# A change to a kernel

A Trainium2 kernel in raw Bass. Each change is traced through the code before it is run; then its result is given, and at the end why.

## The inputs

From the reference program:

~~~python
D_MODEL = 1024
BATCH = 1
SEQ = 128
DEPTH = 1
DEC_BATCH = 1
DEC_SEQ = 512
PAST_LEN = 128
GRID_W = 64
SSD_EXPAND = 2
SSD_D_INNER = SSD_EXPAND * D_MODEL
SSD_HEADDIM = 64
SSD_HEADS = SSD_D_INNER // SSD_HEADDIM
SSD_GROUPS = 8
D_STATE = 128
CONV_W = 5
CHUNK = 128
XBC_DIM = SSD_D_INNER + 2 * SSD_GROUPS * D_STATE
N_HEADS = 16
N_KV_HEADS = 4
HEAD_DIM = D_MODEL // N_HEADS
Q_BLOCK = 128
ROPE_THETA = 10000.0
N_KEYS = 128
N_EXPERTS = N_KEYS * N_KEYS
PEER_HEADS = 8
PEER_TOPK = 16
PEER_DQ = 256
TOK_BLOCK = 128
EPS = 1e-6
IN_SIZES = (SSD_D_INNER, XBC_DIM, SSD_HEADS, SSD_HEADS, N_HEADS * HEAD_DIM,
            N_KV_HEADS * HEAD_DIM, N_KV_HEADS * HEAD_DIM, D_MODEL, D_MODEL)
IN_DIM = SSD_D_INNER + XBC_DIM + 2 * SSD_HEADS + N_HEADS * HEAD_DIM + 2 * N_KV_HEADS * HEAD_DIM + 2 * D_MODEL
kernel_name = "hybrid_ssd_gqa_peer_diffusion_step"
~~~

The reference program's inputs, by name, type and shape:

~~~text
x_prompt: float32 [1, 128, 1024]
x_sample: float32 [1, 512, 1024]
cache_k: float32 [1, 1, 128, 4, 64]
cache_v: float32 [1, 1, 128, 4, 64]
state_ssm_fwd: float32 [1, 1, 32, 64, 128]
state_ssm_bwd: float32 [1, 1, 32, 64, 128]
c: float32 [1, 1024]
c_ctx: float32 [1024]
w_ada: float32 [1, 1024, 6144]
b_ada: float32 [1, 6144]
norm1_w: float32 [1, 1024]
norm2_w: float32 [1, 1024]
w_in: float32 [1, 1024, 9792]
conv_w: float32 [1, 5, 4096]
conv_b: float32 [1, 4096]
a_log_f: float32 [1, 32]
a_log_b: float32 [1, 32]
dt_bias_f: float32 [1, 32]
dt_bias_b: float32 [1, 32]
d_skip: float32 [1, 32]
ssd_norm_w: float32 [1, 2048]
w_ssd_out: float32 [1, 2048, 1024]
q_norm_w: float32 [1, 64]
k_norm_w: float32 [1, 64]
w_attn_out: float32 [1, 1024, 1024]
w_o: float32 [1, 1024, 1024]
w_pq: float32 [1, 1024, 2048]
peer_keys: float32 [1, 8, 2, 128, 128]
peer_u: float32 [1, 16384, 1024]
peer_v: float32 [1, 16384, 1024]
final_norm_w: float32 [1024]
~~~

## The kernel

This version passes the check below. Parts that the changes do not touch are left out, as marked.

~~~python
from contextlib import ExitStack
import concourse.bass as bass
from concourse import mybir
F32 = mybir.dt.float32
F32R = mybir.dt.float32r
U32 = mybir.dt.uint32
BF16 = mybir.dt.bfloat16
ALU = mybir.AluOpType
ACT = mybir.ActivationFunctionType
AX = mybir.AxisListType
P = 128
D = 1024
KD = D // P
T = 640
NT = T // P
TH = T // 2
EPS = 1e-6
# ... lines 18 to 25 left out
NTS = 2
TS = NTS * P
# ... lines 28 to 38 left out
N_SO = 8
# ... lines 40 to 51 left out
U_SO = U_ZG + N_ZG
U_O = U_SO + N_SO
# ... lines 54 to 58 left out
def group(t):
    return 0 if t == 0 else 1
class Stream:
    def __init__(self, nc, K):
        self.nc, self.K = nc, K
    def load(self, sp, n, slot):
        K = self.K
# ... lines 66 to 70 left out
        K = self.K
# ... lines 72 to 75 left out
    def lo(self, dve, n, slot):
        K = self.K
        dve.wait_ge(K.w_hi_done, n + 1)
        self.nc.vector.tensor_tensor(K.wlo[slot][:, :], K.raw[slot][:, :], K.whi[slot][:, :].bitcast(F32),
                                     ALU.subtract).then_inc(K.w_lo_done, 1)
# ... lines 81 to 87 left out
def phase_modulate(nc, K, ctx):
    S = Stream(nc, K)
    sem = K.phase_semaphores(ctx)
    sb = lambda n, s, d=F32: ctx.enter_context(nc.sbuf_tensor(n, s, d))
# ... lines 92 to 110 left out
    ps_x = [[quarters(K.bank[b]) for b in pair] for pair in ((0, 1), (2, 3), (4, 7))]
# ... lines 112 to 115 left out
    sq_done = sem("m_sq"); ms_done = sem("m_ms"); rt_done = sem("m_rt"); rstd_done = sem("m_rstd")
    xn_done = sem("m_xn"); xT_done = sem("m_xT"); xT_ev = sem("m_xT_ev"); dt_mm = sem("m_dt_mm"); dt_ev = sem("m_dt_ev"); hf_done = sem("m_hf"); hhi_done = sem("m_hhi"); hlo_done = sem("m_hlo")
# ... lines 118 to 153 left out
    def _(act):
# ... lines 155 to 160 left out
        for t in range(NT):
            if t:
                act.wait_ge(sq_done, t)
            nc.scalar.activation(sq, xt[:, t, :], ACT.Square, accum_out=ssq[:, t:t + 1]).then_inc(sq_done, 1)
        act.wait_ge(ms_done, 1)
        nc.scalar.activation(rstd[:, :], ssq[:, :], ACT.Sqrt).then_inc(rt_done, 1)
        for t in range(NT):
            for h in range(2):
                act.wait_ge(xT_done, 2 * t + h + 1)
                nc.scalar.activation(xT[:, 4 * h:4 * h + 4, t * P:(t + 1) * P], ps_x[t % 3][h][:, :, :], ACT.Copy).then_inc(xT_ev, 1)
# ... lines 171 to 178 left out
        for kd in range(KD):
            for g, cols in ((group(0), slice(0, P)), (group(1), slice(P, T))):
                nc.scalar.activation(xT[:, kd, cols], xT[:, kd, cols], ACT.Identity, scale=K.mul1[:, kd, g:g + 1],
                                     bias=K.add1[:, kd, g:g + 1]).then_inc(hf_done, 1)
# ... lines 183 to 188 left out
    def _(dve):
        K.enter(dve)
        def split(kd):
            dve.wait_ge(hf_done, 2 * kd + 2)
            nc.vector.tensor_copy(K.hT[0][:, kd, :], xT[:, kd, :]).then_inc(hhi_done, 1)
            dve.wait_ge(hhi_done, kd + 1)
            nc.vector.tensor_tensor(K.hT[1][:, kd, :], xT[:, kd, :], K.hT[0][:, kd, :].bitcast(F32), ALU.subtract).then_inc(hlo_done, 1)
        nc.vector.memset(ps_row[:, :], 0.0).then_inc(row_zero, 1)
        dve.wait_ge(sq_done, NT)
        nc.vector.tensor_scalar(ssq[:, :], ssq[:, :], 1.0 / D, EPS, ALU.mult, ALU.add).then_inc(ms_done, 1)
        dve.wait_ge(rt_done, 1)
        nc.vector.reciprocal(rstd[:, :], rstd[:, :]).then_inc(rstd_done, 1)
        dve.wait_ge(rstd_done, 1)
        for t in range(NT):
            nc.vector.tensor_scalar(xt[:, t, :], xt[:, t, :], rstd[:, t:t + 1], None, ALU.mult).then_inc(xn_done, 1)
# ... lines 204 to 217 left out
        nc.vector.tensor_tensor(dtwl[:, :], dtw[:, :], dtwh[:, :].bitcast(F32), ALU.subtract).then_inc(dtw_lo, 1)
        S.lo(dve, 0, 0)
        for kd in range(KD):
# ... lines 221 to 223 left out
    K.x_turned, K.ada_taken, K.steps_split, K.steps_moved, K.lows_done = xT_done, ada_used, dtw_lo, dt_ev, hlo_done
    K.steps_mm, K.masks_made = dt_mm, iota_done
    @block.tensor
    def _(pe):
        K.enter(pe)
        pe.sem_inc(K.hilo_free, 2)
        def transposes(t):
            pe.wait_ge(xn_done, t + 1)
            for h in range(2):
                if t >= 3:
                    pe.wait_ge(xT_ev, 2 * (t - 3) + h + 1)
                for k in range(4):
                    kd = 4 * h + k
# ... lines 237 to 261 left out
        for kd in range(KD):
            pe.wait_ge(hlo_done, kd + 1)
# ... lines 264 to 273 left out
def phase_tokens(nc, K, ctx):
    S = Stream(nc, K)
    sem = K.phase_semaphores(ctx)
    sb = lambda n, s, d=F32: ctx.enter_context(nc.sbuf_tensor(n, s, d))
    PAIRS = N_TOK // 2
    QH, KH = 8, NKV
    PARTS = (3, 4, 2, 5)
# ... lines 281 to 286 left out
    bias = sb("dt_bias", [P, 64]); nega = sb("nega", [P, 64])
# ... lines 288 to 295 left out
    ss = [sb(f"q_ss{i}", [P, QH]) for i in range(2)]
# ... lines 297 to 302 left out
    mm_done = sem("t_mm"); sq_done = sem("t_sq"); ms_done = sem("t_ms"); rt_done = sem("t_rt"); x_read = sem("t_x_read")
    v_done = sem("t_v"); src_done = sem("t_src"); ck_done = sem("t_ck"); k0_done = sem("t_k0"); tr_done = sem("t_tr"); tr_ev = sem("t_tr_ev")
# ... lines 305 to 325 left out
    def _(sp):
# ... lines 327 to 339 left out
        sp.dma_start(bias[:, 0:32], bc(K.dt_bias_f)).then_inc(par_in, 16)
        sp.dma_start(bias[:, 32:64], bc(K.dt_bias_b)).then_inc(par_in, 16)
# ... lines 342 to 351 left out
        for j in range(4):
            for i, part in enumerate((2, 5)):
                sp.dma_start(b_row[32 * j:32 * j + 2, i * UC:(i + 1) * UC],
                             K.b_ada[:, part * D + j * UC:part * D + (j + 1) * UC].partition_broadcast(2).rearrange("a o d -> a (o d)")).then_inc(brow_in, 16)
# ... lines 356 to 369 left out
        for j in range(4):
            for i in range(2):
                sp.dma_start(K.gates[0:2, i * D + j * UC:i * D + (j + 1) * UC], b_row[32 * j:32 * j + 2, i * UC:(i + 1) * UC]).then_inc(g_out, 16)
# ... lines 373 to 378 left out
    def _(pool):
# ... lines 380 to 383 left out
        for n, w in enumerate((wq, wk)):
            for f in range(2):
                part = w[:, :].rearrange("p (a f d) -> p a f d", a=2, f=2)[:, :, f, :].unsqueeze(1).to_broadcast([P, 4, 2, 16])
# ... lines 387 to 392 left out
    def _(act):
        K.enter(act)
        def square(i, t):
            act.wait_ge(mm_done, NT * i + t + 1)
            n = (QH if i < 2 else KH) * HD
            nc.scalar.activation(sq[t % 2][:, 0:n], ps[t][:, 0:n], ACT.Square).then_inc(sq_done, 1)
            if i == 2:
                nc.scalar.activation(K.vals[:, t, :], ps[t][:, n:2 * UC], ACT.Copy).then_inc(v_done, 1)
        def root(i, t):
            c = NT * i + t
            act.wait_ge(ms_done, c + 1)
            n = QH if i < 2 else KH
            nc.scalar.activation(ss[c % 2][:, 0:n], ss[c % 2][:, 0:n], ACT.Sqrt).then_inc(rt_done, 1)
        def evacuate(g):
            n = turn[g]
            act.wait_ge(tr_done, n + 1)
# ... lines 409 to 418 left out
        nc.scalar.activation(ex[:, :, :], ax[:, :, :], ACT.Exp, scale=-1.0).then_inc(ex_done, 1)
# ... lines 420 to 454 left out
    def _(dve):
# ... lines 456 to 462 left out
        def normed(i, t):
# ... lines 464 to 467 left out
            dve.wait_ge(sq_done, c + 1)
            link(nc.vector.tensor_reduce(s, heads(sq[t % 2][:, 0:n * HD]), axis=AX.X, op=ALU.add))
            nc.vector.tensor_scalar(s, s, 1.0 / HD, EPS, ALU.mult, ALU.add).then_inc(ms_done, 1)
            dve.wait_ge(rt_done, c + 1)
# ... lines 472 to 477 left out
            if turn[g] >= 3 and g >= 4:
                dve.wait_ge(tr_done, turn[g - 3] + 1)
            kd = o[:, :].rearrange("p (h c d) -> p h c d", h=KH, c=2)
            if t == 0:
# ... lines 482 to 484 left out
                else:
# ... lines 486 to 488 left out
                    nc.vector.tensor_copy(kd[:, :, 1, :], heads(kn0[:, :])).then_inc(src_done, 1)
# ... lines 490 to 504 left out
            if i == 2:
                nc.vector.tensor_copy(kd[:, :, 1, :], kd[:, :, 0, :]).then_inc(src_done, 1)
# ... lines 507 to 535 left out
        for i in range(PAIRS):
# ... lines 537 to 541 left out
            if i == 0:
                dve.wait_ge(small, 32)
                dve.wait_ge(tr_done, turn[COLS] + 1)
# ... lines 545 to 550 left out
                nc.vector.tensor_copy(K.add2[:, :, :], modc[:, 0:8, :]).then_inc(scale_done, 1)
                nc.vector.tensor_scalar(K.mul2[:, :, :], modc[:, 8:16, :], 1.0, None, ALU.add).then_inc(scale_done, 1)
                dve.wait_ge(scale_done, 2)
                for g in range(2):
                    nc.vector.tensor_tensor(K.mul2[:, :, g], K.mul2[:, :, g], n2[:, :], ALU.mult).then_inc(scale_done, 1)
# ... lines 556 to 562 left out
    def _(pe):
# ... lines 564 to 572 left out
        def transposes(g):
# ... lines 574 to 588 left out
            mm.then_inc(tr_done, 1)
# ... lines 590 to 646 left out
def phase_attention(nc, K, ctx):
    S = Stream(nc, K)
    sem = K.phase_semaphores(ctx)
    sb = lambda n, s, d=F32: ctx.enter_context(nc.sbuf_tensor(n, s, d))
    SCALE = float(HD) ** -0.5
    STEPS = [(hp, qt) for hp in range(NH // 2) for qt in range(1, NT)]
    PARTS = [(hp, half) for hp in range(NH // 2) for half in range(2)]
# ... lines 654 to 702 left out
    def _(pe):
# ... lines 704 to 730 left out
        def pv(i):
            hp, half = PARTS[i]
            kv = slice((hp // 2) * HD, (hp // 2 + 1) * HD)
            rows = [slice(64 * e, 64 * e + 64) for e in range(2)]
            pe.wait_ge(ptev, 2 * (4 * hp + 2 * half + 2))
# ... lines 736 to 743 left out
        def piece(p):
            m, half = p // 2, p % 2
# ... lines 746 to 776 left out
    def _(dve):
# ... lines 778 to 788 left out
        def normalise(j, e):
            dve.wait_ge(exp_done, 2 * j + e + 1)
            n = 2 if first(j) else 1
            nc.vector.reciprocal(rc[:, j, e, 0:n], sm[:, j, e, 0:n]).then_inc(rc_done, 1)
# ... lines 793 to 797 left out
        def output(i):
            hp, half = PARTS[i]
            dve.wait_ge(pv_done, i + 1)
            if half == 0:
                nc.vector.tensor_copy(K.QT[:, hp, 0:P], ps_o[:, 2 * P:3 * P])
            at = P + 2 * P * half
# ... lines 804 to 817 left out
        for j in range(J + 2):
# ... lines 819 to 828 left out
            if j == 1:
                S.lo(dve, U_SSD + 1, 1)
            if j in LO_AT and j < J:
                S.lo(dve, U_SSD + LO_AT[j] + 2, LO_AT[j] % 2)
# ... lines 833 to 838 left out
        K.last_output = lambda dve: output(len(PARTS) - 1)
        K.last_convolution = last_convolution
        K.leave(dve)
    @block.scalar
    def _(act):
        K.enter(act)
        act.wait_ge(zero, 1)
        def exponentials(j, e):
# ... lines 847 to 849 left out
            ins = nc.scalar.activation(prob[j % 2][:, e, :], scores[:, e, :], ACT.Exp, bias=nb[:, j, e, 0:1], scale=SCALE,
                                       accum_out=sm[:, j, e, 0:1])
            if first(j):
                ins = nc.scalar.activation(prob0[:, e, :], scores0[:, e, :], ACT.Exp, bias=nb[:, j, e, 1:2], scale=SCALE,
                                           accum_out=sm[:, j, e, 1:2])
# ... lines 855 to 891 left out
        K.last_silu = lambda act: silu(GROUPS - 1)
        K.leave(act)
    K.last_store, K.xc_out = (lambda sp: store_xc(sp, GROUPS - 1)), xc_out
    K.all_sums, K.outputs_copied = pv_done, oev
def phase_attn_out(nc, K, ctx):
    S = Stream(nc, K)
    sem = K.phase_semaphores(ctx)
    sb = lambda n, s, d=F32: ctx.enter_context(nc.sbuf_tensor(n, s, d))
# ... lines 900 to 923 left out
    def _(pe):
        K.enter(pe)
        for i in range(N_AT):
# ... lines 927 to 931 left out
            for m in range(2):
                for k in range(KD):
                    if i == 0 and m == 0 and k % 2 == 0:
                        pe.wait_ge(ol_done, k // 2 + 1)
                    cols = slice(m * P, (m + 1) * P)
# ... lines 937 to 963 left out
    def _(dve):
        K.enter(dve)
        for q in range(4):
# ... lines 967 to 969 left out
            nc.vector.tensor_tensor(oT[1][:, 2 * q:2 * q + 2, :], K.QT[:, 2 * q:2 * q + 2, :],
                                    oT[0][:, 2 * q:2 * q + 2, :].bitcast(F32), ALU.subtract).then_inc(ol_done, 1)
        S.lo(dve, U_AT + 1, 1)
        K.last_convolution(dve)
        for i in range(N_AT - 1):
            S.lo(dve, U_AT + i + 2, i % 2)
        K.leave(dve)
    K.yb_evicted, K.yb_out = ev_done, out_done
def phase_ssd(nc, K, ctx):
    S = Stream(nc, K)
    sem = K.phase_semaphores(ctx)
    sb = lambda n, s, d=F32: ctx.enter_context(nc.sbuf_tensor(n, s, d))
# ... lines 982 to 1015 left out
    z_mm, z_copied, z_silu, gz_done, sq_done = sem("s_zmm"), sem("s_zcp"), sem("s_zsilu"), sem("s_gz"), sem("s_sq_done")
# ... lines 1017 to 1100 left out
    def _(pool):
# ... lines 1102 to 1105 left out
        def build_rT(b):
# ... lines 1107 to 1110 left out
            for r, part in ((0, dAh[:, c, at:at + HPG].bitcast(F32)), (1, K.dtA[:, c, at:at + HPG])):
                ins = nc.gpsimd.tensor_tensor(rT[:, 0, r], per_head(part, P), K.tri_le[:, :].unsqueeze(1).to_broadcast([P, HPG, P]), ALU.mult)
# ... lines 1113 to 1126 left out
        def skip(b):
# ... lines 1128 to 1130 left out
            if b >= 2:
                pool.wait_ge(sq_done, b - 1)
# ... lines 1133 to 1157 left out
    def _(pe):
# ... lines 1159 to 1208 left out
        def piece(u, i):
# ... lines 1210 to 1213 left out
            if s == 0:
                n, tc = u // 2 * NT + i, slice(i * P, (i + 1) * P)
# ... lines 1216 to 1221 left out
            else:
                m, half = i // 2, i % 2
                n = u // 2 * 2 + m
                if half == 0 and n:
                    pe.wait_ge(g_copied, n)
                cols = slice(m * P, (m + 1) * P)
                for k in range(4 * half, 4 * half + 4):
# ... lines 1229 to 1233 left out
                if half:
# ... lines 1235 to 1256 left out
    def _(act):
# ... lines 1258 to 1279 left out
        def backward_rT(b):
            g, c = b // NT, b % NT
            for r, part in ((0, dAh[:, :, :].bitcast(F32)), (1, K.dtA)):
                for h in range(HPG):
                    at = 4 * g + HEADS + h
                    ins = nc.scalar.activation(rT[:, 1, r, h, :], K.tri_ge[:, :], ACT.Copy, scale=part[:, c, at:at + 1])
# ... lines 1286 to 1291 left out
        def evacuate(u, i):
            if u % 2 == 0:
# ... lines 1294 to 1296 left out
                if u >= 4:
                    f = n - 2 * NT
                    act.wait_ge(sq_done, f + 1)
# ... lines 1300 to 1313 left out
        def squares(f):
            g, c = f // NT, f % NT
            act.wait_ge(gz_done, f + 1)
            nc.scalar.activation(xd[f % 2][:, :], zst[g % 2][:, c, :], ACT.Square, accum_out=K.ssq[:, c, g:g + 1]).then_inc(sq_done, 1)
# ... lines 1318 to 1340 left out
    def _(dve):
        K.enter(dve)
        dve.wait_ge(dA_hi, 1)
        nc.vector.tensor_tensor(K.dtA[:, :, :], K.dtA[:, :, :], dAh[:, :, :].bitcast(F32), ALU.subtract).then_inc(dA_lo, 1)
# ... lines 1345 to 1394 left out
        for q in range(SLOTQ + 1):
            a, b, f = ssd_steps(q)
            if q == 1:
                S.lo(dve, U_ZG + 1, 1)
# ... lines 1399 to 1406 left out
            for u in last_pieces(q - 1):
                S.lo(dve, U_ZG + u + 2, u % 2)
        K.leave(dve)
def phase_ssd_out(nc, K, ctx):
    S = Stream(nc, K)
    sem = K.phase_semaphores(ctx)
    sb = lambda n, s, d=F32: ctx.enter_context(nc.sbuf_tensor(n, s, d))
# ... lines 1414 to 1417 left out
    K.merged_hi_last = sb("o_mhl", [P, 2, T], F32R)
# ... lines 1419 to 1421 left out
    wc = sb("o_wc", [P, NK]); ss = sb("o_ss", [P, NT]); rrow = sb("o_rrow", [P, T])
    with ExitStack() as rows_ctx:
        y = [rows_ctx.enter_context(nc.sbuf_tensor(f"o_y{i}", [P, NT, GW], F32)) for i in range(3)]
    K.merged_hi = sb("o_mh", [P, 6, T], F32R)
    ps = [[ctx.enter_context(nc.psum_tensor(f"o_ps{s}{i}", [P, 512], F32)) for i in range(4)] for s in range(2)]
    diag = mb[1][:, 0, :].rearrange("p (t c) -> p t c", t=NT)
    HALF = (slice(0, 3), slice(3, NT))
    ld = [sem("o_ld0"), sem("o_ld1")]
    y_in = [sem(f"o_y_in{i}") for i in range(3)]; w_in = sem("o_w_in")
    ss_done = sem("o_ss_done"); ms_done = sem("o_ms"); rt_done = sem("o_rt"); r_done = sem("o_r"); diag_done = sem("o_diag_done")
    row_mm = sem("o_row_mm"); row_done = sem("o_row"); tr_done = sem("o_tr"); hi_done = sem("o_hi"); lo_done = sem("o_lo")
# ... lines 1433 to 1440 left out
    def columns(b):
        return slice(HALF[b].start * P, HALF[b].stop * P)
    block = K.block
    @block.sync
    def _(sp):
        K.enter(sp)
        def rows(g):
            if g >= 3:
                sp.wait_ge(tr_done, 4 * (g - 2))
# ... lines 1450 to 1473 left out
    def _(pe):
# ... lines 1475 to 1485 left out
        def transposes(k):
# ... lines 1487 to 1492 left out
            for b in range(2):
# ... lines 1494 to 1496 left out
                mm.then_inc(tr_done, 1)
        def product(kk, s, m, wh, wl):
            k, cols = kk % KD, slice(m * P, (m + 1) * P)
# ... lines 1500 to 1503 left out
        def weights(half):
            return [x[half][:, :].rearrange("p (k c) -> p k c", k=KD) for x in (K.whi, K.wlo)]
# ... lines 1506 to 1508 left out
        for kk in range(NK):
            half = kk // KD
            if kk % KD == 0:
                S.ready(pe, U_SO + half)
            pe.wait_ge(lo_done, 2 * kk + 2)
            for m in range(2):
                mm = product(kk, 0, m, *weights(half))
# ... lines 1516 to 1521 left out
        for c in range(1, 4):
            pe.wait_ge(K.so_free, 4 * c + 4)
            for half in range(2):
                S.ready(pe, 2 * c + (U_SO + half))
                for m in range(2):
                    for k in range(KD):
                        mm = product(half * KD + k, c % 2, m, *weights(half))
                if half:
# ... lines 1530 to 1543 left out
    def _(act):
        K.enter(act)
        def high(k):
            for b in range(2):
                act.wait_ge(tr_done, 2 * k + b + 1)
                nc.scalar.activation(K.yT[0][:, k, columns(b)], tr_bank(k, b)[:, 0:width(b)], ACT.Copy, scale=wc[:, k:k + 1]).then_inc(hi_done, 1)
# ... lines 1550 to 1552 left out
        act.wait_ge(ms_done, 1)
        nc.scalar.activation(ss[:, :], ss[:, :], ACT.Sqrt).then_inc(rt_done, 1)
        act.wait_ge(r_done, 1)
        for t in range(NT):
            nc.scalar.activation(diag[:, t, :], K.ident[:, :], ACT.Copy, scale=ss[:, t:t + 1]).then_inc(diag_done, 1)
# ... lines 1558 to 1578 left out
        S.hi(act, U_O + 1, 1)
        K.leave(act)
    @block.vector
    def _(dve):
        K.enter(dve)
        def low(k):
            for b in range(2):
                dve.wait_ge(hi_done, 2 * k + b + 1)
                nc.vector.scalar_tensor_tensor(K.yT[1][:, k, columns(b)], tr_bank(k, b)[:, 0:width(b)], wc[:, k:k + 1],
                                               K.yT[0][:, k, columns(b)].bitcast(F32), ALU.mult, ALU.subtract).then_inc(lo_done, 1)
        def merged_low(c):
            dve.wait_ge(mh, c + 1)
            nc.vector.tensor_tensor(K.merged_lo[:, 2 * c:2 * c + 2, :], K.merged[:, 2 * c:2 * c + 2, :],
                                    merged_high_of(c).bitcast(F32), ALU.subtract).then_inc(ml, 1)
        nc.vector.tensor_reduce(ss[:, :], K.ssq[:, :, :], axis=AX.X, op=ALU.add).then_inc(ss_done, 1)
        dve.wait_ge(ss_done, 1)
        nc.vector.tensor_scalar(ss[:, :], ss[:, :], 1.0 / DI, EPS, ALU.mult, ALU.add).then_inc(ms_done, 1)
        dve.wait_ge(rt_done, 1)
        nc.vector.reciprocal(ss[:, :], ss[:, :]).then_inc(r_done, 1)
        dve.wait_ge(w_in, 16)
        for k in range(NK):
            low(k)
            if k == 14:
                S.lo(dve, U_SO + 2, 0)
        for c in range(4):
            s = c % 2
            if c:
                S.lo(dve, 2 * c + (U_SO + 2), 0)
# ... lines 1607 to 1617 left out
            dve.wait_ge(other, c + 1)
            nc.vector.tensor_tensor(K.merged[:, 2 * c:2 * c + 2, :], mb[s][:, :, :], ga[s][:, :, :], ALU.add).then_inc(added, 1)
            if c < 3:
                S.lo(dve, 2 * c + (U_SO + 3), 1)
        merged_low(3)
        S.lo(dve, U_O + 1, 1)
        K.leave(dve)
    K.all_products, K.merged_split = mm_done, ml
def phase_mix_out(nc, K, ctx):
    S = Stream(nc, K)
    sem = K.phase_semaphores(ctx)
    sb = lambda n, s, d=F32: ctx.enter_context(nc.sbuf_tensor(n, s, d))
    high = lambda k: K.merged_hi[:, k, :] if k < 6 else K.merged_hi_last[:, k - 6, :]
    x = sb("x_x", [P, NT, D]); g1 = sb("x_g1", [P, 2, D])
    sb("x_place_of_the_high_parts", [P, 2, T], F32R)
    scratch = sb("x_scratch", [P, 4 * D + 2 * UC])
    flat = scratch[:, :]
    hfS = [flat[:, i * D:(i + 1) * D].rearrange("p (k c) -> p k c", k=KD) for i in range(2)]
# ... lines 1636 to 1649 stand in the diff
        K.enter(sp)
        sp.wait_ge(K.all_products, 4)
        sp.dma_start(x[:, :, :], K.x.rearrange("(t p) d -> p t d", p=P)).then_inc(x_in, 16)
        for g in range(2):
            sp.dma_start(g1[:, g, :], K.gates[g:g + 1, 0:D].partition_broadcast(P).rearrange("p o d -> p (o d)")).then_inc(x_in, 16)
        for n in range(U_O, U_PQ):
            S.load(sp, n + 3, (n + 3) % 2)
        for t in range(NT):
            sp.wait_ge(res, NT + t + 1)
# ... lines 1659 to 1667 stand in the diff
    def _(pe):
        K.enter(pe)
        def transposes(t):
            pe.wait_ge(xn_done, t + 1)
# ... lines 1672 to 1678 stand in the diff
        for n in range(U_O, U_PQ):
            i, s = (n - U_O) // 2, n % 2
            S.ready(pe, n)
            wh, wl = (w[s][:, :].rearrange("p (k c) -> p k c", k=KD) for w in (K.whi, K.wlo))
            def product(t, k):
                tc = slice(t * P, (t + 1) * P)
                return mm3(nc, ps[t][:, s * UC:(s + 1) * UC], (high(k)[:, tc], K.merged_lo[:, k, tc]),
                           (wh[:, k, :], wl[:, k, :]), k == 0, k == KD - 1)
            if n == U_O:
                pe.wait_ge(K.so_free, 8 + 4 * 3)
                for k in range(KD):
                    if k % 2 == 0:
                        pe.wait_ge(K.merged_split, k // 2 + 1)
                    for t in range(NT - 1):
                        product(t, k)
                pe.wait_ge(K.so_free, 8 + 4 * 4)
            for t in range(NT - 1 if n == U_O else 0, NT):
                if i and s == 0:
                    pe.wait_ge(scaled, t + 1)
                for k in range(KD):
                    mm = product(t, k)
                if s == 1:
                    mm.then_inc(mm_done, 1)
            pe.drain().then_inc(K.hilo_free, 1)
        for t in range(NT):
            transposes(t)
        K.leave(pe)
# ... lines 1706 to 1730 stand in the diff
            if t:
                modulated(t - 1)
            if t == 3:
                S.hi(act, U_PQ + 1, 1)
        modulated(NT - 1)
        K.leave(act)
    @block.vector
    def _(dve):
        K.enter(dve)
        def residual(i, t):
            n = NT * i + t
            dve.wait_ge(mm_done, n + 1)
            cols = slice(i * 512, (i + 1) * 512)
            if n:
                dve.wait_ge(res, n)
            nc.vector.tensor_tensor(tmp, ps[t][:, :], g1[:, group(t), cols], ALU.mult).then_inc(scaled, 1)
# ... lines 1747 to 1771 stand in the diff
            if t < NT:
                normed(t)
            if t + 1 < NT:
                residual(1, t + 1)
            if t == 0:
                S.lo(dve, U_PQ, 0)
# ... lines 1778 to 1783 stand in the diff
    S = Stream(nc, K)
    sem = K.phase_semaphores(ctx)
    sb = lambda n, s, d=F32: ctx.enter_context(nc.sbuf_tensor(n, s, d))
    LOW = -3.0e38
    keys = sb("r_keys", [P, 2 * PH, NKEYS])
    q = [sb(f"r_q{i}", [P, 2, T]) for i in range(2)]
    sc = [sb(f"r_sc{i}", [P, NT, 2, NKEYS]) for i in range(2)]
    v16 = sb("r_v16", [P, NT, 2, TOPK]); i16 = sb("r_i16", [P, NT, 2, TOPK], U32); f16 = sb("r_f16", [P, NT, 2, TOPK], BF16)
    NC = 64
    cand = sb("r_cand", [P, NT, NC])
    bv = sb("r_bv", [P, NT, TOPK])
    ki = sb("r_ki", [P, 3, NT, TOPK], U32); kf = sb("r_kf", [P, 3, NT * TOPK])
    ka = sb("r_ka", [P, 3, NT * TOPK]); kp = sb("r_kp", [P, 2, NT * TOPK]); kc = sb("r_kc", [P, 2, NT, TOPK], BF16)
    name = sb("r_name", [P, 2, TOPK]); names = sb("r_names", [P, 2, TOPK, TOPK], BF16)
    eq = sb("r_eq", [P, 2, NT, TOPK, TOPK], BF16)
    fr = sb("r_fr", [P, 2, NT, TOPK, TOPK], BF16); f_done = sem("r_f_done"); fr_done = sem("r_fr_done"); bs = sb("r_bs", [P, NT, TOPK]); be = sb("r_be", [P, NT, TOPK])
    sm = sb("r_sm", [P, NT])
    slots = sb("r_slots", [P, 3, NT, SLOTS])
    PART = (slice(0, TS), slice(TS, T))
# ... lines 1803 to 1819 left out
    tr_done = sem("r_tr"); ev_done = sem("r_ev")
# ... lines 1821 to 1851 left out
    def _(pe):
        K.enter(pe)
        def queries(h, s):
# ... lines 1855 to 1858 left out
            for m in range(2):
                for k in range(KD):
                    cols = slice(m * P, (m + 1) * P)
                    for lhs, r, first, last in ((wh, 0, k == 0, False), (wh, 1, False, False), (wl, 0, False, k == KD - 1)):
                        for h, part in enumerate((K.h2S, K.h2D)):
                            mm = nc.tensor.matmul(ps[2 * m + h], lhs[:, k, cols], part[r][:, k, :], start=first, stop=last)
# ... lines 1865 to 1895 left out
        for t in range(NTD):
            if t:
                pe.wait_ge(ev_done, t)
            for r in range(3):
                mm = nc.tensor.transpose(ps_t[:, r, :], slots[:, r, NTS + t, :], K.ident[:, :])
            mm.then_inc(tr_done, 1)
        K.leave(pe)
    @block.scalar
    def _(act):
# ... lines 1905 to 1956 left out
        for t in range(NTD):
            act.wait_ge(tr_done, t + 1)
# ... lines 1959 to 1961 left out
    def _(dve):
# ... lines 1963 to 1976 left out
        def search(h, s):
# ... lines 1978 to 1988 left out
            S.lo(dve, h + U_PQ + 2, h % 2)
            dve.wait_ge(top_done, h + 1)
            top16([(cand[:, t], bv[:, t, :], ki[:, 2, t, :]) for t in range(NT)])
            nc.vector.tensor_tensor(bs[:, :, :], bv[:, :, :], bv[:, :, 0:1].to_broadcast([P, NT, TOPK]), ALU.subtract).then_inc(sub_done, 1)
# ... lines 1993 to 2003 left out
            stage([nc.vector.tensor_tensor(kcf[:, 1], kp[:, 1], kf[:, 2], ALU.subtract)])
# ... lines 2005 to 2011 left out
        def look_up(h):
            slot = slice(TOPK * h, TOPK * (h + 1))
# ... lines 2014 to 2021 left out
        def weights(h):
            slot = slice(TOPK * h, TOPK * (h + 1))
            dve.wait_ge(be_done, h + 1)
            stage([nc.vector.tensor_reduce(sm[:, :], be[:, :, :], axis=AX.X, op=ALU.add)])
            stage([nc.vector.reciprocal(sm[:, :], sm[:, :])])
# ... lines 2027 to 2037 left out
        nc.vector.scalar_tensor_tensor(K.sidx[:, :, :], slots[:, 0, 0:NTS, :], float(NKEYS), slots[:, 1, 0:NTS, :], ALU.mult, ALU.add).then_inc(chain, 1)
        nc.vector.tensor_copy(K.sgate[:, :, :], slots[:, 2, 0:NTS, :]).then_inc(chain, 1)
        K.leave(dve)
G_PAIRED = 5
def phase_gates(nc, K, ctx):
    sem = K.phase_semaphores(ctx)
    sb = lambda n, s, d=F32: ctx.enter_context(nc.sbuf_tensor(n, s, d))
# ... lines 2045 to 2047 left out
    hots = [sb("e_hot", [P, Q, P])] + [v.rearrange("p (q c) -> p q c", q=Q) for v in
            [K.ysum[:, i, :] for i in range(2)] + [K.h32[:, :, :].rearrange("p k t -> p (k t)")[:, i * D:(i + 1) * D] for i in range(3)]]
# ... lines 2050 to 2058 left out
    K.ae_in = sem("p_ae_in"); K.ve_in = [sem("p_ve_in0"), sem("p_ve_in1")]
    K.gate_products, K.gates_copied, K.rows_copied, K.last_gates = mm_done, ev_done, row_done, stage[(BLOCKS - 1) % 2]
    block = K.block
    @block.sync
    def _(sp):
# ... lines 2064 to 2067 left out
        sp.wait_ge(row_mm, NTS)
# ... lines 2069 to 2099 left out
    def _(pe):
        K.enter(pe)
        def rows(t):
            if t:
                pe.wait_ge(row_done, 2 * t)
            for k in range(KD):
                o = ps_h[k // 4][:, k % 4, :]
                nc.tensor.matmul(o, K.h2S[0][:, k, t * P:(t + 1) * P], identr[:, :], start=True, stop=False)
                mm = nc.tensor.matmul(o, K.h2S[1][:, k, t * P:(t + 1) * P], identr[:, :], start=False, stop=True)
            mm.then_inc(row_mm, 1)
        pe.wait_ge(id_done, 1)
        for g in range(ALL):
            if g < NTS:
# ... lines 2113 to 2124 left out
    def _(act):
        K.enter(act)
        nc.scalar.activation(identr[:, :], K.ident[:, :], ACT.Copy).then_inc(id_done, 1)
        for g in range(ALL):
            if g < NTS:
# ... lines 2130 to 2141 left out
def phase_experts(nc, K, ctx):
    sem = K.phase_semaphores(ctx)
    sb = lambda n, s, d=F32: ctx.enter_context(nc.sbuf_tensor(n, s, d))
# ... lines 2145 to 2152 left out
    sb("p_place_of_the_early_rows", [P, 4 * D])
# ... lines 2154 to 2157 left out
    AE, VE = K.hidden_early, K.v_rows_early
    uv = sb("p_uv", [P, RING, 2 * D])
# ... lines 2160 to 2162 left out
    ss = sb("p_ss", [P, NT])
    gate2 = K.raw[0][:, 0:D]
    norm_w = K.raw[1][:, 0:D]
    res = [ys[:, 0, :]] + [VE[i][:, j, :] for i in range(2) for j in range(2)]
    fin = uv[:, 3:6, :].rearrange("p a d -> p (a d)")[:, 0:NT * D].rearrange("p (t d) -> p t d", t=NT)
    sq = uv[:, 6, 0:D]
# ... lines 2169 to 2179 left out
    scaled = sem("p_scaled"); summed = sem("p_summed"); sq_done = sem("p_sq_done"); ms_done = sem("p_ms"); rt_done = sem("p_rt")
    r_done = sem("p_r"); o_done = sem("p_o"); out = sem("p_out")
# ... lines 2182 to 2186 left out
    def _(sp):
# ... lines 2188 to 2214 left out
        for r in range(R):
# ... lines 2216 to 2233 left out
            if r == TILE0 + 2:
                sp.wait_ge(dot_done, SLOTS)
                sp.dma_start(K.hrow[:, 0, :], K.gates[0:1, D:2 * D].partition_broadcast(P).rearrange("p o d -> p (o d)")).then_inc(gate0_in, 16)
# ... lines 2237 to 2240 left out
        for t in range(1, NT):
            sp.dma_start(res[t], K.x2_dram[t * P:(t + 1) * P, :]).then_inc(res_in, 16)
        sp.wait_ge(K.w_lo_done, U_EXP + 2 * R - 1)
        sp.dma_start(gate2, K.gates[1:2, D:2 * D].partition_broadcast(P).rearrange("p o d -> p (o d)")).then_inc(gate_in, 16)
        sp.wait_ge(K.w_lo_done, U_EXP + 2 * R)
        sp.dma_start(norm_w, K.final_norm_w.partition_broadcast(P).rearrange("p o d -> p (o d)")).then_inc(norm_in, 16)
        for t in range(NT - 1):
            sp.wait_ge(o_done, t + 1)
            sp.dma_start(K.out_y[t * P:(t + 1) * P, :], res[t]).then_inc(out, 16)
        for d in range(2):
            cols = slice(d * 512, (d + 1) * 512)
            sp.wait_ge(o_done, NT + d)
            sp.dma_start(K.out_y[T - P:T, cols], res[NT - 1][:, cols]).then_inc(out, 16)
# ... lines 2254 to 2256 left out
    def _(pool):
        K.enter(pool)
        for k in range(NTS * SLOTS):
# ... lines 2260 to 2272 left out
    def _(pe):
        K.enter(pe)
        def hidden(r):
# ... lines 2276 to 2278 left out
            for m in range(2):
                if r:
                    pe.wait_ge(a_done, 2 * r + (m - 1))
                for k in range(KD):
                    cols = slice(m * P, (m + 1) * P)
                    nc.tensor.matmul(ps_a[m][:, :], wh[:, k, cols], K.h2D[0][:, k, :], start=k == 0, stop=False)
                    nc.tensor.matmul(ps_a[m][:, :], wh[:, k, cols], K.h2D[1][:, k, :], start=False, stop=False)
                    mm = nc.tensor.matmul(ps_a[m][:, :], wl[:, k, cols], K.h2D[0][:, k, :], start=False, stop=k == KD - 1)
                mm.then_inc(a_mm, 1)
        def output(r):
# ... lines 2289 to 2295 left out
            for o, (t, d) in enumerate(OUTS):
                tc, dc = slice(t * P, (t + 1) * P), slice(d * 512, (d + 1) * 512)
# ... lines 2298 to 2313 left out
        pe.wait_ge(K.rows_copied, 2 * NTS)
# ... lines 2315 to 2323 left out
    def _(act):
# ... lines 2325 to 2340 left out
        def slot_gelu(r, part):
            at = 8 * (r % 2)
            a, b = (0, COUNT[r] - 2) if part == 0 else (COUNT[r] - 2, COUNT[r])
            act.wait_ge(dot_done, FIRST[r] + b)
            nc.scalar.activation(sg[:, at + a:at + b], sa[:, at + a:at + b], ACT.Gelu_apprx_tanh).then_inc(sg_done, 1)
        for r in range(R):
# ... lines 2347 to 2359 left out
            if r == SQUARE0:
                act.wait_ge(summed0, 1)
                nc.scalar.activation(K.hrow[:, 0, :], res[0], ACT.Square, accum_out=ss[:, 0:1]).then_inc(sq_done, 1)
        for t in range(NT + 1):
            if 1 <= t < NT:
                act.wait_ge(summed, t)
                act.wait_ge(sq_done, t)
                nc.scalar.activation(sq, res[t], ACT.Square, accum_out=ss[:, t:t + 1]).then_inc(sq_done, 1)
            if t:
                act.wait_ge(ms_done, t)
                nc.scalar.activation(ss[:, t - 1:t], ss[:, t - 1:t], ACT.Sqrt).then_inc(rt_done, 1)
        K.leave(act)
    @block.vector
    def _(dve):
# ... lines 2374 to 2377 left out
        def split_lo(unit):
            slot = slot_of(unit)
            dve.wait_ge(K.w_hi_done, unit + 1)
            nc.vector.tensor_tensor(K.wlo[slot][:, :], K.raw[slot][:, :], K.whi[slot][:, :].bitcast(F32),
                                    ALU.subtract).then_inc(K.w_lo_done, 1)
# ... lines 2383 to 2394 left out
        def w_lo(r):
# ... lines 2396 to 2398 left out
            nc.vector.tensor_tensor(Wl[r % 2][:, :, :], A[:, :, :], Wh[r % 2][:, :, :].bitcast(F32), ALU.subtract).then_inc(wl_done, 1)
        def dot(r, j):
# ... lines 2401 to 2403 left out
            nc.vector.tensor_tensor_reduce(uv[:, b, 0:D], uv[:, b, 0:D], K.hrow[:, t, :], 1.0, 0.0, ALU.mult, ALU.add,
                                           sa[:, at:at + 1]).then_inc(dot_done, 1)
        def slot_weight(r, part):
            a, b = (0, COUNT[r] - 2) if part == 0 else (COUNT[r] - 2, COUNT[r])
            at, k = 8 * (r % 2), FIRST[r] + a
            dve.wait_ge(sg_done, 2 * r + part + 1)
            nc.vector.tensor_tensor(sw[:, at + a:at + b], sg[:, at + a:at + b],
                                    K.sgate[:, k // SLOTS, k % SLOTS:k % SLOTS + b - a], ALU.mult).then_inc(sw_done, 1)
            dve.wait_ge(sw_done, 2 * r + part + 1)
        def take(r, j):
# ... lines 2414 to 2417 left out
            nc.vector.scalar_tensor_tensor(ys[:, t, :], uv[:, b, D:2 * D], sw[:, at:at + 1], ys[:, t, :], ALU.mult, ALU.add).then_inc(v_done, 1)
        for r in range(R):
# ... lines 2420 to 2450 left out
            if r == GATE0:
                dve.wait_ge(gate0_in, 16)
                dve.wait_ge(v_done, SLOTS)
                nc.vector.tensor_tensor(res[0], res[0], K.hrow[:, 0, :], ALU.mult).then_inc(gated0, 1)
            if r == ADD0:
                dve.wait_ge(res0_in, 16)
                nc.vector.tensor_tensor(res[0], res[0], K.hrow[:, 0, :], ALU.add).then_inc(summed0, 1)
        def residual(t):
            if t < NTS:
                nc.vector.tensor_tensor(fin[:, t, :], ys[:, t, :], gate2, ALU.mult).then_inc(scaled, 2)
            else:
                for d in range(2):
                    cols = slice(d * 512, (d + 1) * 512)
                    nc.vector.tensor_tensor(fin[:, t, cols], ps_y[2 * (t - NTS) + d][:, :], gate2[:, cols], ALU.mult).then_inc(scaled, 1)
            dve.wait_ge(scaled, 2 * t)
            nc.vector.tensor_tensor(res[t], res[t], fin[:, t, :], ALU.add).then_inc(summed, 1)
        def mean_square(t):
            dve.wait_ge(sq_done, t + 1)
            nc.vector.tensor_scalar(ss[:, t:t + 1], ss[:, t:t + 1], 1.0 / D, EPS, ALU.mult, ALU.add).then_inc(ms_done, 1)
        def norm(t):
            dve.wait_ge(rt_done, t + 1)
            nc.vector.reciprocal(ss[:, t:t + 1], ss[:, t:t + 1]).then_inc(r_done, 1)
            dve.wait_ge(r_done, t + 1)
            for cols in (slice(0, D),) if t < NT - 1 else (slice(0, 512), slice(512, D)):
                nc.vector.scalar_tensor_tensor(res[t][:, cols], res[t][:, cols], ss[:, t:t + 1], norm_w[:, cols], ALU.mult, ALU.mult).then_inc(o_done, 1)
# ... lines 2476 to 2478 left out
        dve.wait_ge(v_done, NTS * SLOTS)
        for t in range(NT + 2):
            if NTS <= t < NT - 1:
                dve.wait_ge(y_tile, t - NTS + 1)
# ... lines 2483 to 2491 left out
def run_phase(nc, K, phase, begins=True, ends=True):
    if begins:
        K.new_ctx, K.new_sems, K.phases_left = ExitStack(), [], K.phases_run
# ... lines 2495 to 2497 left out
        def sem(name):
            sems.append(sem_ctx.enter_context(nc.semaphore(name)))
            return sems[-1]
# ... lines 2501 to 2511 left out
    K.phase_semaphores, K.clear_previous, K.enter, K.leave = phase_semaphores, clear_previous, enter, leave
# ... lines 2513 to 2516 left out
        K.previous_ctx, K.previous_sems = K.new_ctx, K.new_sems
def build(nc, K):
    ctx = ExitStack()
    with ctx:
        sb = lambda n, s, d=F32: ctx.enter_context(nc.sbuf_tensor(n, s, d))
        sem = lambda n: ctx.enter_context(nc.semaphore(n))
        K.raw = [sb(f"w_raw{i}", [P, 8 * UC]) for i in range(2)]
        K.whi = [sb(f"w_hi{i}", [P, 8 * UC], F32R) for i in range(2)]
        K.wlo = [sb(f"w_lo{i}", [P, 8 * UC], F32R) for i in range(2)]
        K.w_loaded = [sem("w_loaded0"), sem("w_loaded1")]
        K.previous_ctx, K.previous_sems = ExitStack(), []
        K.left, K.phases_run = sem("phases_left"), 0
        K.block = ctx.enter_context(nc.Block())
        K.w_hi_done, K.w_lo_done, K.hilo_free = (sem(n) for n in ("w_hi_done", "w_lo_done", "hilo_free"))
        K.ident, K.ones, K.iota = sb("ident", [P, P]), sb("ones", [P, P]), sb("iota", [P, P])
        K.tri_le, K.tri_gt, K.tri_ge, K.tri_lt = (sb(n, [P, P]) for n in ("tri_le", "tri_gt", "tri_ge", "tri_lt"))
        K.mul1, K.add1, K.mul2, K.add2 = (sb(n, [P, KD, 2]) for n in ("mul1", "add1", "mul2", "add2"))
        K.silu_c = sb("silu_c", [P, KD, 2])
        K.ssq = sb("ssd_ssq", [P, NT, GROUPS])
        K.dt, K.dtA = sb("dt", [P, NT, 64]), sb("dtA", [P, NT, 64])
        K.decay = sb("decay", [P, 6, NT * HEADS])
        with ExitStack() as h_ctx:
            K.hT = [h_ctx.enter_context(nc.sbuf_tensor(f"hT{i}", [P, KD, T], F32R)) for i in range(2)]
            with ExitStack() as o:
                K.QT = o.enter_context(nc.sbuf_tensor("QT", [P, KD, T], F32))
                with ExitStack() as kv:
# ... lines 2543 to 2545 left out
                    with ExitStack() as banks:
                        K.bank = [K.pieces[:, 0, :], K.pieces[:, 1, :]]
                        K.bank += [banks.enter_context(nc.psum_tensor(f"t_bank{i}", [P, 2 * UC], F32)) for i in range(2, 8)]
# ... lines 2549 to 2553 left out
        K.so_free = sem("so_free")
        with ExitStack() as m:
            K.merged = m.enter_context(nc.sbuf_tensor("merged", [P, KD, T], F32))
        K.merged_lo = sb("merged_lo", [P, KD, T], F32R)
# ... lines 2558 to 2560 left out
        K.h2D = [sb(f"h2D{i}", [P, KD, TD], F32R) for i in range(2)]
        flat = K.merged[:, :, :].rearrange("p k t -> p (k t)")
        K.hrow, K.ysum = (flat[:, i * NTS * D:(i + 1) * NTS * D].rearrange("p (t d) -> p t d", t=NTS) for i in range(2))
        K.sidx, K.sgate = (flat[:, 4 * D + i * NTS * SLOTS:4 * D + (i + 1) * NTS * SLOTS].bitcast(d).rearrange("p (t s) -> p t s", t=NTS)
                           for i, d in enumerate((U32, F32)))
        K.g_out = [sem("g_out0"), sem("g_out1")]
        K.gathered = [sem(f"gathered{b}") for b in range(RING)]
        with ExitStack() as s:
            v_at = nc.sbuf_base
            K.h2S = [s.enter_context(nc.sbuf_tensor(f"h2S{i}", [P, KD, TS], F32R)) for i in range(2)]
# ... lines 2571 to 2573 left out
            K.v_rows_early = [nc.alloc_sbuf_tensor_at(f"p_ve{i}", [P, 2, D], F32, offset=v_at + i * 8 * D) for i in range(2)]
            K.hidden_early = nc.alloc_sbuf_tensor_at("p_ae", [P, 2, TD], F32, offset=nc.sbuf_base + 9 * 4 * P + 16 * 4 * D)
            run_phase(nc, K, phase_route)
            run_phase(nc, K, phase_gates, ends=False)
        run_phase(nc, K, phase_experts, begins=False)
# ... lines 2579 to 2582 left out
def kernel(**inputs):
# ... lines 2584 to 2593 left out
    ssd = np.stack([pack_units(xs), pack_units(np.stack([bc.reshape(D, 8, P), cc.reshape(D, 8, P)], 2).reshape(D, 2048))], 1).reshape(16, P, 2048)
# ... lines 2595 to 2597 left out
    v = a["peer_v"][0].reshape(64, 2, P, D).transpose(0, 2, 1, 3).reshape(64, P, 2048)
    u_early = u[list(EARLY)].reshape(len(EARLY), P, 8, 2, P).transpose(0, 3, 1, 2, 4).reshape(len(EARLY), 2, P, D)
# ... lines 2600 to 2607 left out
    arrays = {
# ... lines 2609 to 2624 left out
        "final_norm_w": a["final_norm_w"].reshape(1, D),
# ... lines 2626 to 2629 left out
    K = Shared()
    for name, v in arrays.items():
        setattr(K, name, nc.dram_tensor("in_" + name, v.shape, F32, kind="ExternalInput").ap())
    outs = {"y": (T, D), "new_k": (P, 256), "new_v": (P, 256), "new_sf": (P, HEADS, HP), "new_sb": (P, HEADS, HP)}
# ... lines 2634 to 2638 left out
        setattr(K, name, nc.dram_tensor(name, shape, F32, kind="Internal").ap())
# ... lines 2640 to 2645 left out
~~~

## The check

Each version is built for the chip and then run in the instruction-level simulator with its race detector on. The run must end, and the outputs must be finite and agree with the reference within bounds. A version can fail by a data race, a semaphore race, a deadlock, NaN or inf, wrong values, a read of memory that it has not written, or a refusal by the build. The simulator fills memory that was never written with NaN and refuses most reads of bytes that still belong to an earlier tile. The race detector takes semaphore waits and drains, with what follows from them, as order. Queue order serves between TensorE's matmuls and transposes, except in the row-tile case below; on another engine it does not order a compute instruction's write after an earlier compute instruction's read, whatever the distance. It also counts as data races, when nothing orders them, two engines on one PSUM bank and 32-partition quadrant, reads included; two matmuls from different row tiles of one tiling mode into one bank and quadrant; and two Pool instructions in which different Q7 cores both read or both write the same 16 partitions, the cores being counted from each operand's start partition. A wait on an engine's compute instruction covers its earlier compute instructions. Most reads of SBUF or PSUM bytes last written under another tensor's name are refused, padding included.

## Change 1, to the kernel above

~~~diff
--- before.py
+++ after.py
@@ -1636,14 +1636,15 @@
     xn = [flat[:, (2 + i) * D:(3 + i) * D] for i in range(2)]
     tmp = flat[:, 4 * D:4 * D + 2 * UC]
     hf = lambda t: hfS[t] if t < NTS else K.h32[:, :, (t - NTS) * P:(t - NTS + 1) * P]
-    ss = sb("x_ss", [P, NT])
+    ss = sb("x_ss", [P, 2, NT])
     ps = [ctx.enter_context(nc.psum_tensor(f"x_ps{t}", [P, 2 * UC], F32)) for t in range(NT)]
     ps_x = [ctx.enter_context(nc.psum_tensor(f"x_px{i}", [P, 4, P], F32)) for i in range(3)]
     x_in = sem("x_x_in"); mm_done = sem("x_mm")
     scaled = sem("x_scaled"); res = sem("x_res"); sq_done = sem("x_sq"); ms_done = sem("x_ms"); rt_done = sem("x_rt")
     r_done = sem("x_r"); xn_done = sem("x_xn"); tr_done = sem("x_tr"); hf_done = sem("x_hf_done"); hh = sem("x_hh"); hl = sem("x_hl")
-    x_out = sem("x_out")
+    x_out = sem("x_out"); sq0_done = sem("x_sq0"); hv_done = sem("x_hv_done")
     half = lambda t, h: 2 * t + h
+    ON_ACT = 5
     block = K.block
     @block.sync
     def _(sp):
@@ -1659,9 +1660,15 @@
             sp.dma_start(K.x2_dram[t * P:(t + 1) * P, :], x[:, t, :]).then_inc(x_out, 16)
             sp.wait_ge(x_out, 16 * (t + 1))
         K.leave(sp)
+    def part(t):
+        return (K.h2S, slice(t * P, (t + 1) * P)) if t < NTS else (K.h2D, slice((t - NTS) * P, (t - NTS + 1) * P))
     @block.gpsimd
     def _(pool):
         K.enter(pool)
+        for t in range(NT):
+            (high_part, low_part), tc = part(t)
+            pool.wait_ge(hh, t + 1)
+            nc.gpsimd.tensor_tensor(low_part[:, :, tc], hf(t), high_part[:, :, tc].bitcast(F32), ALU.subtract).then_inc(hl, 1)
         K.clear_previous(pool)
         K.leave(pool)
     @block.tensor
@@ -1672,7 +1679,10 @@
             for h in range(2):
                 n = half(t, h)
                 if n >= 3:
-                    pe.wait_ge(hf_done, 4 * (n - 2))
+                    before, side = (n - 3) // 2, (n - 3) % 2
+                    pe.wait_ge(hf_done, ON_ACT * before + (ON_ACT if side else 4))
+                    if side:
+                        pe.wait_ge(hv_done, (KD - ON_ACT) * (before + 1))
                 for k in range(4):
                     mm = nc.tensor.transpose(ps_x[n % 3][:, k, :], xn[t % 2][:, (4 * h + k) * P:(4 * h + k + 1) * P], K.ident[:, :])
                 mm.then_inc(tr_done, 1)
@@ -1706,25 +1716,31 @@
     @block.scalar
     def _(act):
         K.enter(act)
+        def first_squares(t):
+            act.wait_ge(res, t + 1)
+            if t >= 2:
+                act.wait_ge(sq0_done, t - 1)
+            nc.scalar.activation(xn[t % 2][:, 0:512], x[:, t, 0:512], ACT.Square, accum_out=ss[:, 0, t:t + 1]).then_inc(sq0_done, 1)
         def squares(t):
             act.wait_ge(res, NT + t + 1)
             if t >= 2:
                 act.wait_ge(tr_done, 2 * (t - 1))
-            nc.scalar.activation(xn[t % 2], x[:, t, :], ACT.Square, accum_out=ss[:, t:t + 1]).then_inc(sq_done, 1)
+            nc.scalar.activation(xn[t % 2][:, 512:D], x[:, t, 512:D], ACT.Square, accum_out=ss[:, 1, t:t + 1]).then_inc(sq_done, 1)
         def root(t):
             act.wait_ge(ms_done, t + 1)
-            nc.scalar.activation(ss[:, t:t + 1], ss[:, t:t + 1], ACT.Sqrt).then_inc(rt_done, 1)
+            nc.scalar.activation(ss[:, 0, t:t + 1], ss[:, 0, t:t + 1], ACT.Sqrt, scale=1.0 / D).then_inc(rt_done, 1)
         def modulated(t):
-            for h in range(2):
-                n = half(t, h)
+            for kd in range(ON_ACT):
+                n = half(t, kd // 4)
                 act.wait_ge(tr_done, n + 1)
-                for k in range(4):
-                    kd = 4 * h + k
-                    nc.scalar.activation(hf(t)[:, kd, :], ps_x[n % 3][:, k, :], ACT.Identity,
-                                         scale=K.mul2[:, kd, group(t):group(t) + 1],
-                                         bias=K.add2[:, kd, group(t):group(t) + 1]).then_inc(hf_done, 1)
+                nc.scalar.activation(hf(t)[:, kd, :], ps_x[n % 3][:, kd % 4, :], ACT.Identity,
+                                     scale=K.mul2[:, kd, group(t):group(t) + 1],
+                                     bias=K.add2[:, kd, group(t):group(t) + 1]).then_inc(hf_done, 1)
         for n in range(U_O, U_PQ - 1):
             S.hi(act, n + 2, n % 2)
+            if n == U_O + 1:
+                for t in range(NT):
+                    first_squares(t)
         for t in range(NT):
             squares(t)
             root(t)
@@ -1747,25 +1763,31 @@
             dve.wait_ge(scaled, n + 1)
             nc.vector.tensor_tensor(x[:, t, cols], x[:, t, cols], tmp, ALU.add).then_inc(res, 1)
         def normed(t):
+            dve.wait_ge(sq0_done, t + 1)
             dve.wait_ge(sq_done, t + 1)
-            nc.vector.tensor_scalar(ss[:, t:t + 1], ss[:, t:t + 1], 1.0 / D, EPS, ALU.mult, ALU.add).then_inc(ms_done, 1)
+            nc.vector.tensor_scalar(ss[:, 0, t:t + 1], ss[:, 0, t:t + 1], ss[:, 1, t:t + 1], EPS * D, ALU.add, ALU.add).then_inc(ms_done, 1)
             dve.wait_ge(rt_done, t + 1)
-            nc.vector.reciprocal(ss[:, t:t + 1], ss[:, t:t + 1]).then_inc(r_done, 1)
+            nc.vector.reciprocal(ss[:, 0, t:t + 1], ss[:, 0, t:t + 1]).then_inc(r_done, 1)
             dve.wait_ge(r_done, t + 1)
             if t >= 2:
                 dve.wait_ge(tr_done, 2 * (t - 1))
-            nc.vector.tensor_scalar(xn[t % 2], x[:, t, :], ss[:, t:t + 1], None, ALU.mult).then_inc(xn_done, 1)
+            nc.vector.tensor_scalar(xn[t % 2], x[:, t, :], ss[:, 0, t:t + 1], None, ALU.mult).then_inc(xn_done, 1)
+        def modulated(t):
+            n = half(t, 1)
+            dve.wait_ge(tr_done, n + 1)
+            for kd in range(ON_ACT, KD):
+                nc.vector.tensor_scalar(hf(t)[:, kd, :], ps_x[n % 3][:, kd % 4, :], K.mul2[:, kd, group(t):group(t) + 1],
+                                        K.add2[:, kd, group(t):group(t) + 1], ALU.mult, ALU.add).then_inc(hv_done, 1)
         def split(t):
-            dve.wait_ge(hf_done, KD * (t + 1))
-            part = K.h2S if t < NTS else K.h2D
-            tc = slice(t * P, (t + 1) * P) if t < NTS else slice((t - NTS) * P, (t - NTS + 1) * P)
-            nc.vector.tensor_copy(part[0][:, :, tc], hf(t)).then_inc(hh, 1)
-            dve.wait_ge(hh, t + 1)
-            nc.vector.tensor_tensor(part[1][:, :, tc], hf(t), part[0][:, :, tc].bitcast(F32), ALU.subtract).then_inc(hl, 1)
+            dve.wait_ge(hf_done, ON_ACT * (t + 1))
+            dve.wait_ge(hv_done, (KD - ON_ACT) * (t + 1))
+            (high_part, _), tc = part(t)
+            nc.vector.tensor_copy(high_part[:, :, tc], hf(t)).then_inc(hh, 1)
         dve.wait_ge(x_in, 48)
         for t in range(NT):
             residual(0, t)
-        S.lo(dve, U_O + 2, 0)
+            if t == 0:
+                S.lo(dve, U_O + 2, 0)
         S.lo(dve, U_O + 3, 1)
         residual(1, 0)
         for t in range(NT + 1):
@@ -1778,6 +1800,7 @@
             if t == 4:
                 S.lo(dve, U_PQ + 1, 1)
             if t:
+                modulated(t - 1)
                 split(t - 1)
         K.leave(dve)
 def phase_route(nc, K, ctx):
~~~

### Trace

1. The hunks, in order.
- Hunk 1: `ss` grows from [P, NT] to [P, 2, NT]; new semaphores `sq0_done`, `hv_done`; `ON_ACT = 5`.
- Hunk 2: helper `part(t)`; Pool takes over the low-part subtract, waits on `hh`, increments `hl`, then runs `K.clear_previous(pool)`.
- Hunk 3: the TensorE wait before reusing `ps_x[n % 3]` becomes a wait on `hf_done` and, where `side` is 1, on `hv_done`.
- Hunk 4: ScalarE gains `first_squares` (columns 0:512, dummy output `xn[t % 2][:, 0:512]`, sum into `ss[:, 0, t]`); `squares` covers columns 512:D into `ss[:, 1, t]`; `root` gains `scale=1.0 / D`; `modulated` covers kd 0..4 only.
- Hunk 5: VectorE `normed` adds the two sums and `EPS * D`; a new VectorE `modulated` covers kd 5..7 from `ps_x`; `split` keeps the high copy only; `S.lo(dve, U_O + 2, 0)` moves to after `residual(0, 0)`.
- Hunk 6: VectorE calls `modulated(t - 1)` before `split(t - 1)`.

2. The banks. `ps_x[i]` has shape [P, 4, P] in fp32: 4 × 128 × 4 = 2048 bytes per partition. The Trainium skill, page "PSUM — Partial Sum Buffer", gives a bank as 2 KiB per partition and states that two engines on one bank and quadrant collide, reads against reads and disjoint columns included. So each `ps_x[i]` holds one bank's worth over all 128 partitions. Half n = 2t + h lands in `ps_x[n % 3]`, and `tr_done` reaches n + 1 when it is complete.

3. Who reads each half. ScalarE: `for kd in range(ON_ACT): n = half(t, kd // 4)`, reading `ps_x[n % 3][:, kd % 4, :]`. For kd 0..3 this is half 2t, columns 0..3. For kd = 4 it is half 2t + 1, column block 0. VectorE: `n = half(t, 1)`, reading `ps_x[n % 3][:, kd % 4, :]` for kd 5, 6, 7, which is column blocks 1, 2, 3 of half 2t + 1.
- t = 0: ScalarE kd 4 reads `ps_x[1][:, 0, :]`; VectorE reads `ps_x[1][:, 1:4, :]`.
- t = 2: n = 5, both read `ps_x[2]`.
- t = 4: n = 9, both read `ps_x[0]`.
Both engines therefore read the same tensor, on all four quadrants, on every trip.

4. Does anything order those two reads? Take t = 0.
- ScalarE kd 4 waits on `act.wait_ge(tr_done, n + 1)`, value 2. Its queue order is `squares(1)`, `root(1)`, `modulated(0)`. The last thing it learned from VectorE is `act.wait_ge(ms_done, t + 1)` in `root(1)`, value 2, from the first instruction of `normed(1)`. That precedes VectorE's `modulated(0)`, so it does not put VectorE's reads first.
- VectorE's trip t = 1 runs `normed(1)`, `residual(1, 2)`, `modulated(0)`, `split(0)`. The waits before the PSUM reads are `sq0_done` 2, `sq_done` 2, `rt_done` 2, `r_done`, `mm_done`, `res`, `scaled` and `dve.wait_ge(tr_done, n + 1)`, value 2. The latest ScalarE instruction covered is `root(1)`, which comes before ScalarE's `modulated(0)`.
- Through TensorE: `tr_done` 2 comes from `transposes(0)`, where n is 0 and 1, below 3, so no wait on `hf_done` lies behind it. `mm_done` comes from matmuls issued before all transposes.
- `dve.wait_ge(hf_done, ON_ACT * (t + 1))` would give the order, but it stands in `split`, after the three reads.
No wait links ScalarE's read of `ps_x[1][:, 0, :]` with VectorE's reads of `ps_x[1][:, 1:4, :]` in either direction. The check counts two engines on one bank and quadrant as a data race, reads included. The pair is unordered whatever the timing.

5. An earlier place: `first_squares`. It writes `xn[t % 2][:, 0:512]` after `act.wait_ge(res, t + 1)`. For t = 2 the wait `sq0_done >= 1` covers the write of t = 0 to `xn[0]`; for t = 4 `sq0_done >= 3` covers t = 2. It reads `x[:, t, 0:512]`, written by `residual(0, t)`; `residual(1, t)` writes columns 512:1024 only. The later VectorE write of `xn[0]` in `normed(0)` waits on `sq0_done` 1 and `sq_done` 1. `squares(0)` is issued after `first_squares(4)`, and a wait on an engine's compute instruction covers its earlier compute instructions, so `sq_done >= 1` orders all five dummy writes before it. Closed by `dve.wait_ge(sq_done, t + 1)`.

6. Can the new order hang? `first_squares` runs after `S.hi(act, U_O + 3, ...)` at n = U_O + 1 and needs `res` 1..5. VectorE's `residual(0, t)` needs `mm_done` up to 5, from unit U_O + 1. Between `residual(0, 0)` and `residual(0, 1)` stands `S.lo(dve, U_O + 2, 0)`, which waits on `K.w_hi_done >= U_O + 3`, supplied by the ScalarE call at n = U_O, before `first_squares`. `S.lo(dve, U_O + 3, 1)` needs the call at n = U_O + 1, also before it. The body of `S.hi` is left out. The printed lines show no cycle.

7. TensorE's reuse waits. n = 3: `before` 0, `side` 0, `hf_done >= 4`, the four reads of `ps_x[0]`. n = 4: `side` 1, `hf_done >= 5` and `hv_done >= 3`, all readers of half 1. n = 9: `before` 3, `side` 0, `hf_done >= 19`, which is 15 + 4, the readers of half 6. The counts match. For progress, VectorE's `normed(2)` needs of `tr_done` no more than 2, and `modulated(1)` needs `tr_done >= 4`, which needs `xn_done` 2 and `hf_done` 4, both reachable; `transposes(2)` needs `hv_done` 3 from trip 1. These waits are all met.

8. The arithmetic. `ss0 + ss1 + EPS * D`, scaled by 1/D inside the Sqrt, equals mean square plus EPS. The pointer scalar `ss[:, 1, t:t + 1]` is written by `squares(t)` and read after `sq_done >= t + 1`. Each `ss[:, 0, t]` is written by `first_squares(t)` before its first read. The VectorE modulation, PSUM value times `K.mul2` plus `K.add2`, equals the ScalarE form, has one PSUM input and two fp32 pointer scalars. The values agree.

9. The Pool subtract. Its operands `hf(t)`, `high_part`, `low_part` are all in SBUF and start at partition 0, so each Q7 core keeps its own 16 partitions. `pool.wait_ge(hh, t + 1)` covers the copy, which followed the waits on `hf_done` and `hv_done` in `split`. The output has dtype F32R; whether Pool may write it, the Trainium skill does not say. How the next phase learns of Pool's last write depends on `K.leave` and `K.enter`, whose lines are left out.

10. Weighing. Steps 5 to 8 close. Step 9 leaves two points that the printed lines do not decide, neither shown to be a fault. Step 4 is certain on every schedule: at t = 0 ScalarE's kd 4 read and VectorE's kd 5..7 reads share the bank of `ps_x[1]` with no wait between them, and the same recurs for every t. The forecast is a data race in the form of a PSUM bank conflict.

Verdict before the run: it fails with a data race (chance of passing: 5 in 100).

### Result

The version failed with a data race.

~~~text
PsumBankConflict: PSUM bank conflict (core 0): Activation READ(x_px1) and the earlier DVE READ(x_px1) both use PSUM bank 6, partitions 0-31, and nothing orders them: the earlier instruction is DVE instruction #1206 and engine Activation is only synchronized with DVE instructions through #1199.
Prior Instruction I-14498 : DVE TensorScalarPtr out=[dt.float32@x_scratch_set+896:[[4608, 128], [1, 128]]] in=[dt.float32@x_px1_set+384:[[512, 128], [1, 128]], dt.float32@mul2_set+14:[[16, 128], [1, 1]], dt.float32@add2_set+14:[[16, 128], [1, 1]]] op0=AluOpType.mult reverse0=False op1=AluOpType.add reverse1=False apply_transpose=False is_tensor_scalar_addr=False is_scalar_tensor_tensor=False is_tensor_tensor_scan=False negate_second_output=False  update:S[x_hv_done]++1
Current Instruction I-14373 : ACT Activation wait:S[x_tr]>=2 out=[dt.float32@x_scratch_set+512:[[4608, 128], [1, 128]]] in=[dt.float32@x_px1_set:[[512, 128], [1, 128]], dt.float32@add2_set+8:[[16, 128], [1, 1]], dt.float32@mul2_set+8:[[16, 128], [1, 1]], 0] func=ActivationFunctionType.Identity  update:S[x_hf_done]++1
~~~

## Trying a fix

Step 4 found this: at t = 0 `Activation` reads kd 4 from `x_px1` after `x_tr` >= 2, while DVE #1206 reads kd 7 at +384, with DVE known only through #1199. VectorE's existing `hf_done` wait must move from `split` ahead of the reads, preserving the work split.

~~~diff
--- before.py
+++ after.py
@@ -1776,9 +1776,9 @@
             n = half(t, 1)
             dve.wait_ge(tr_done, n + 1)
+            dve.wait_ge(hf_done, ON_ACT * (t + 1))
             for kd in range(ON_ACT, KD):
                 nc.vector.tensor_scalar(hf(t)[:, kd, :], ps_x[n % 3][:, kd % 4, :], K.mul2[:, kd, group(t):group(t) + 1],
                                         K.add2[:, kd, group(t):group(t) + 1], ALU.mult, ALU.add).then_inc(hv_done, 1)
         def split(t):
-            dve.wait_ge(hf_done, ON_ACT * (t + 1))
             dve.wait_ge(hv_done, (KD - ON_ACT) * (t + 1))
             (high_part, _), tc = part(t)
~~~

`hf_done >= 5 * (t + 1)` covers kd 4 before VectorE reads the bank. Before ScalarE reads that bank again, TensorE's `hv_done` wait and `tr_done` order VectorE's reads. ScalarE's `modulated(t)` needs only `ms_done` from `normed(t + 1)`, already issued, and `tr_done`, so no cycle appears. `split` still follows the moved wait. The remaining risk is a hidden fault around Pool's late `clear_previous` or the phase handover, whose bodies are left out. Chance of passing: 87 in 100.

The patched version passed the check.

The detector reported no race in this run; the patched version was not run on a chip. The moved wait cures the fault and keeps the split. VectorE's kd 5..7 give up overlap with ScalarE's kd 0..4. The forecast's "needs only `ms_done`" is false: ScalarE's `squares(t + 1)` also waits on `res`, `S.hi` stands before `modulated(3)` and `modulated(4)`, and t = 4 has no `normed(5)`. The claim of no cycle therefore also rested on the left-out body of `S.hi`, which the try did not say; the run did end. The remark on left-out bodies was a guess.

## Why change 1 failed

The rule is in the check's text and in the Trainium skill, page "PSUM — Partial Sum Buffer": two engines on one bank and quadrant collide, reads against reads and disjoint columns included. That page reports an error status and wrong data for colliding readers, so on a chip the unpatched version can return wrong data when the two engines' reads overlap in time (not run). Before the change, only ScalarE read `ps_x`.

The trace in hindsight. The forecast was right; steps 3 and 4 decided it, and they hold. Step 6 rested on the left-out body of `S.hi`, step 9 on the left-out `K.leave` and `K.enter`; both said so. The patched version keeps the Pool subtract, `first_squares` and the moved `S.lo`, so the check accepts Pool's F32R output, its hand-over to the next phase and the new order; that settles nothing about the chip.

To carry over. When the evacuation of a PSUM tensor is split between ScalarE and VectorE, map each index to its bank and 32-partition quadrant and check that the two engines never share both, or that a wait orders their reads. Disjoint columns of one bank and quadrant do not keep them apart.
